# Adaptive-modulation stage reworked: one padded-window accumulation per layer, separate spread stage, layer 1 moved ahead of the first expert stage

A Trainium2 kernel in raw Bass, reviewed for correctness before it was run.

## The reference

~~~python
import math
import jax, jax.numpy as jnp
from jax import lax
import numpy as np
D_MODEL = 1024
BATCH = 1
SEQ = 512
DEPTH = 2
N_MIXERS = 2
N_CONV = (DEPTH + 1) // 2
N_ATTN = DEPTH // 2
CONV_WIDTH = 31
N_HEADS = 16
HEAD_DIM = D_MODEL // N_HEADS
BLOCK_Q = 128
PEER_HEADS = 8
PEER_DQ = 256
PEER_DQH = PEER_DQ // 2
N_KEYS = 128
N_EXPERTS = N_KEYS * N_KEYS
PEER_TOPK = 16
PEER_CHUNK = 128
ADA_CHUNKS = 6
EPS = 1e-6
kernel_name = 'hybrid_conv_stickbreak_peer_adaln'
def _rmsnorm(x, g):
    x32 = x.astype(jnp.float32)
    y = x32 * lax.rsqrt(jnp.mean(x32 * x32, axis=-1, keepdims=True) + EPS)
    return y.astype(x.dtype) * g
def _layernorm(x, g, b):
    x32 = x.astype(jnp.float32)
    mu = jnp.mean(x32, axis=-1, keepdims=True)
    var = jnp.mean(jnp.square(x32 - mu), axis=-1, keepdims=True)
    y = (x32 - mu) * lax.rsqrt(var + EPS)
    return y.astype(x.dtype) * g + b
def _conformer_conv(h, w_in, b_in, w_dw, b_dw, ln_g, ln_b, w_out, b_out):
    a, gate = jnp.split(h @ w_in + b_in, 2, axis=-1)
    u = a * jax.nn.sigmoid(gate)
    u = lax.conv_general_dilated(
        u, w_dw[:, None, :], window_strides=(1,),
        padding=[(CONV_WIDTH - 1, 0)],
        dimension_numbers=('NWC', 'WIO', 'NWC'),
        feature_group_count=D_MODEL) + b_dw
    u = jax.nn.silu(_layernorm(u, ln_g, ln_b))
    return u @ w_out + b_out
def _stick_breaking_attention(h, w_qkv, w_o):
    B, S, _ = h.shape
    qkv = (h @ w_qkv).reshape(B, S, 3, N_HEADS, HEAD_DIM)
    q = jnp.transpose(qkv[:, :, 0], (0, 2, 1, 3))
    k = jnp.transpose(qkv[:, :, 1], (0, 2, 1, 3))
    v = jnp.transpose(qkv[:, :, 2], (0, 2, 1, 3))
    scale = 1.0 / math.sqrt(HEAD_DIM)
    outs = []
    for blk in range(S // BLOCK_Q):
        q0 = blk * BLOCK_Q
        kend = q0 + BLOCK_Q
        qb = q[:, :, q0:kend]
        kb = k[:, :, :kend]
        vb = v[:, :, :kend]
        z = jnp.einsum('bhqd,bhkd->bhqk', qb, kb).astype(jnp.float32) * scale
        t_idx = q0 + jnp.arange(BLOCK_Q)[:, None]
        s_idx = jnp.arange(kend)[None, :]
        mask = s_idx < t_idx
        log_beta = jax.nn.log_sigmoid(z)
        log_1m = jnp.where(mask, -jax.nn.softplus(z), 0.0)
        log_w = log_beta + lax.cumsum(log_1m, axis=3, reverse=True) - log_1m
        a = jnp.where(mask, jnp.exp(log_w), 0.0).astype(vb.dtype)
        outs.append(jnp.einsum('bhqk,bhkd->bhqd', a, vb))
    o = jnp.concatenate(outs, axis=2)
    o = jnp.transpose(o, (0, 2, 1, 3)).reshape(B, S, N_HEADS * HEAD_DIM)
    return o @ w_o
def _peer(h, w_q, sub_keys, u_tab, v_tab):
    B, S, D = h.shape
    T = B * S
    hf = h.reshape(T, D)
    q = (hf @ w_q).reshape(T, PEER_HEADS, 2, PEER_DQH)
    s = jnp.einsum('thcd,hcnd->thcn', q, sub_keys).astype(jnp.float32)
    top_s, top_i = lax.top_k(s, PEER_TOPK)
    cand = (top_s[:, :, 0, :, None] + top_s[:, :, 1, None, :]).reshape(
        T, PEER_HEADS, PEER_TOPK * PEER_TOPK)
    best_s, best_c = lax.top_k(cand, PEER_TOPK)
    i1 = jnp.take_along_axis(top_i[:, :, 0], best_c // PEER_TOPK, axis=-1)
    i2 = jnp.take_along_axis(top_i[:, :, 1], best_c % PEER_TOPK, axis=-1)
    experts = i1 * N_KEYS + i2
    gates = jax.nn.softmax(best_s, axis=-1).astype(h.dtype)
    n_chunk = T // PEER_CHUNK
    hk = PEER_HEADS * PEER_TOPK
    xs = hf.reshape(n_chunk, PEER_CHUNK, D)
    es = experts.reshape(n_chunk, PEER_CHUNK, hk)
    gs = gates.reshape(n_chunk, PEER_CHUNK, hk)
    def chunk(args):
        xc, ec, gc = args
        u_sel = u_tab[ec]
        act = jax.nn.gelu(jnp.einsum('tkd,td->tk', u_sel, xc), approximate=False) * gc
        return jnp.einsum('tk,tkd->td', act, v_tab[ec])
    y = lax.map(chunk, (xs, es, gs))
    return y.reshape(B, S, D)
def setup_inputs(seed: int = 0) -> dict:
    key = jax.random.key(seed)
    ks = jax.random.split(key, 24)
    D = D_MODEL
    n = jax.random.normal
    f = jnp.float32
    inv = D ** -0.5
    return {
        'x': n(ks[0], (BATCH, SEQ, D), f),
        'c': n(ks[1], (BATCH, D), f),
        'ada_w': n(ks[2], (DEPTH, D, ADA_CHUNKS * D), f) * (0.5 * inv),
        'ada_b': n(ks[3], (DEPTH, ADA_CHUNKS * D), f) * 0.01,
        'norm_mix_g': 1.0 + 0.02 * n(ks[4], (DEPTH, D), f),
        'norm_ffn_g': 1.0 + 0.02 * n(ks[5], (DEPTH, D), f),
        'cv_w_in': n(ks[6], (N_CONV, D, 2 * D), f) * inv,
        'cv_b_in': n(ks[7], (N_CONV, 2 * D), f) * 0.01,
        'cv_w_dw': n(ks[8], (N_CONV, CONV_WIDTH, D), f) * CONV_WIDTH ** -0.5,
        'cv_b_dw': n(ks[9], (N_CONV, D), f) * 0.01,
        'cv_ln_g': 1.0 + 0.02 * n(ks[10], (N_CONV, D), f),
        'cv_ln_b': n(ks[11], (N_CONV, D), f) * 0.01,
        'cv_w_out': n(ks[12], (N_CONV, D, D), f) * inv,
        'cv_b_out': n(ks[13], (N_CONV, D), f) * 0.01,
        'sb_w_qkv': n(ks[14], (N_ATTN, D, 3 * N_HEADS * HEAD_DIM), f) * inv,
        'sb_w_o': n(ks[15], (N_ATTN, N_HEADS * HEAD_DIM, D), f) * (N_HEADS * HEAD_DIM) ** -0.5,
        'pk_w_q': n(ks[16], (DEPTH, D, PEER_HEADS * PEER_DQ), f) * inv,
        'pk_keys': n(ks[17], (DEPTH, PEER_HEADS, 2, N_KEYS, PEER_DQH), f) * PEER_DQH ** -0.5,
        'pk_u': n(ks[18], (DEPTH, N_EXPERTS, D), f) * inv,
        'pk_v': n(ks[19], (DEPTH, N_EXPERTS, D), f),
        'final_g': 1.0 + 0.02 * n(ks[20], (D,), f),
    }
def reference(x, c, ada_w, ada_b, norm_mix_g, norm_ffn_g, cv_w_in, cv_b_in, cv_w_dw,
              cv_b_dw, cv_ln_g, cv_ln_b, cv_w_out, cv_b_out, sb_w_qkv, sb_w_o,
              pk_w_q, pk_keys, pk_u, pk_v, final_g):
    c_act = jax.nn.silu(c)
    for i in range(DEPTH):
        mod = (c_act @ ada_w[i] + ada_b[i])[:, None, :]
        sh1, sc1, g1, sh2, sc2, g2 = jnp.split(mod, ADA_CHUNKS, axis=-1)
        h = _rmsnorm(x, norm_mix_g[i]) * (1.0 + sc1) + sh1
        j = i // N_MIXERS
        if i % N_MIXERS == 0:
            m = _conformer_conv(h, cv_w_in[j], cv_b_in[j], cv_w_dw[j], cv_b_dw[j],
                                cv_ln_g[j], cv_ln_b[j], cv_w_out[j], cv_b_out[j])
        else:
            m = _stick_breaking_attention(h, sb_w_qkv[j], sb_w_o[j])
        x = x + g1 * m
        h = _rmsnorm(x, norm_ffn_g[i]) * (1.0 + sc2) + sh2
        x = x + g2 * _peer(h, pk_w_q[i], pk_keys[i], pk_u[i], pk_v[i])
    return _rmsnorm(x, final_g)
_drawn_inputs = setup_inputs
def setup_inputs(seed=0):
    import zlib
    import numpy as np
    out = dict(_drawn_inputs(seed))
    spreads = {}
    factors = {'norm_mix_g': 2.736,
     'cv_b_in': 4.221,
     'cv_b_dw': 3.205,
     'cv_ln_g': 2.922,
     'cv_ln_b': 4.126,
     'cv_b_out': 3.014,
     'final_g': 2.939}
    for name, (base, spread) in spreads.items():
        noise = np.random.default_rng([zlib.crc32(name.encode()), seed]).standard_normal(out[name].shape)
        drawn = base * np.exp(spread * noise) if base else spread * noise
        out[name] = __import__('jax').numpy.asarray(drawn.astype(out[name].dtype))
    for name, factor in factors.items():
        out[name] = (out[name] * factor).astype(out[name].dtype)
    return out
~~~

## The kernel before

This version passed the check below.

Parts that the change does not touch are left out, as marked.

~~~python
from contextlib import ExitStack, contextmanager
import concourse.bass as bass
from concourse import mybir
F32 = mybir.dt.float32
I32 = mybir.dt.int32
U32 = mybir.dt.uint32
ALU = mybir.AluOpType
ACT = mybir.ActivationFunctionType
AX = mybir.AxisListType
P = 128
D = 1024
SEQ = 512
DEPTH = 2
KB = D // P
TILES = SEQ // P
HALF = 2 * P
WIDTH = 31
HEADS = 16
HD = D // HEADS
PAIRS = HEADS // 2
PH = 8
NK = 128
TOPK = 16
PICKS = PH * TOPK
EPS = 1e-6
LOWEST = -3.0e38
NC = 256
CHUNK = KB * NC
UR = 8
VR = 4
BATCH = 8
BATCHES = PICKS // BATCH
ROUNDS = 4
ROUND = NK // ROUNDS
GROUPS = ROUND
GROUP = HALF // GROUPS
PER_BATCH = NK // (2 * BATCHES)
EARLY = 5
COLS = {}
# ... lines 40 to 44 left out
N_COLS = _at
CHAIN = [("ada", 0, 0, 24),
         ("glu", 0, 0, 8), ("out", 0, 0, 4), ("pk", 0, 0, 8),
         ("glu", 0, 1, 8), ("out", 0, 1, 4), ("pk", 0, 1, 8),
         ("ada", 1, 0, 24),
         ("qkv", 1, 0, 12), ("out", 1, 0, 4), ("pk", 1, 0, 8),
         ("qkv", 1, 1, 12), ("out", 1, 1, 4), ("pk", 1, 1, 8)]
BASE = {}
_n = 0
for _s, _l, _h, _k in CHAIN:
    BASE[_s, _l, _h] = _n
    _n += _k
ADA_CHUNKS = 24
ADA_KEPT = 20
class Steps:
    def __init__(self, engine, sem, met):
        self.engine, self.sem, self.met, self.count, self.static = engine, sem, met, 0, 0
    def apart(self):
        self.engine.sem_inc(self.met, 1)
    def __call__(self, instruction):
        instruction.then_inc(self.sem, 1)
        self.count = self.count + 1
        self.static += 1
        self.engine.wait_ge(self.sem, self.count)
    def behind(self, instruction):
        instruction.then_inc(self.sem, 1)
        self.engine.wait_ge(self.sem, self.count)
        self.count = self.count + 1
        self.static += 1
    def settle(self):
        self.engine.wait_ge(self.sem, self.count)
    @contextmanager
    def loop(self, times, per):
# ... lines 78 to 83 left out
def build(nc, a, out):
    with ExitStack() as ctx:
        def sb(name, shape, dt=F32):
            return ctx.enter_context(nc.sbuf_tensor(name, shape, dt))
        def ps(name):
            return ctx.enter_context(nc.psum_tensor(name, [P, 512], F32))
        def sem(name):
            return ctx.enter_context(nc.semaphore(name))
# ... lines 92 to 96 left out
        v_rows = sb("v_rows", [P, VR, D])
        weights = sb("weights", [P, 2, CHUNK])
        h_rows = sb("h_rows", [P, 2, D])
        h_t = sb("h_t", [P, KB, HALF])
        scratch = sb("scratch", [P, 2 * D + 10 * NK])
        region = sb("region", [P, 2 * ROUND * HALF])
        cols = sb("cols", [P, N_COLS])
        mod_cols = sb("mod_cols", [P, 4, KB])
        c_act = sb("c_act", [P, KB])
        bias_row = sb("bias_row", [1, 2, NC])
        ident = sb("ident", [P, P])
        ones_mean = sb("ones_mean", [P, P])
        one_row = sb("one_row", [1, P])
        zero_row = sb("zero_row", [1, P])
        keep_past = sb("keep_past", [P, P])
        not_past = sb("not_past", [P, P])
        iota16 = sb("iota16", [P, TOPK])
        eps_col = sb("eps_col", [P, 1])
        sumsq = sb("sumsq", [P, 2])
        root = sb("root", [P, 2])
        rstd = sb("rstd", [P, 2])
        iota_keys = sb("iota_keys", [P, NK])
# ... lines 119 to 157 left out
        PAST = WIDTH - 1
        u_t = region[:, 0:KB * (PAST + HALF)].rearrange("p (k t) -> p k t", k=KB)
        c_t = region[:, 2288:4336].rearrange("p (k t) -> p k t", k=KB)
        c_sq = region[:, 4336:6384].rearrange("p (k t) -> p k t", k=KB)
        gate_sig = region[:, 6384:6896].rearrange("p (s t) -> p s t", s=2)
        ln_rstd = region[:, 6896:7152]
        b_out_row = region[:, 7168:8192]
        sh1_row = region[:, 0:1024]
        sc1_row = region[:, 1024:2048]
        g_ffn_row = region[:, 2048:3072]
        c_wide = region[:, 3072:4096].rearrange("p (k m) -> p k m", k=KB)
        final_row = region[:, 0:1024]
        gates_t = region[:, :].rearrange("p (g i t) -> p g i t", g=2, t=HALF)
        out_e = [ps(f"out_e{i}") for i in range(4)]
        acc = [ps("acc0"), ps("acc1")]
        mid = [ps("mid0"), ps("mid1")]
        zed = out_e[0:2]
        def col(name, i=None, n=1):
            at, size = COLS[name]
            return cols[:, at:at + size] if i is None else cols[:, bass.ds(i + at, n)]
        cols_in, x_in, b_out_in, g_ffn_in, final_in, keys_in = map(
            sem, ("cols_in", "x_in", "b_out_in", "g_ffn_in", "final_in", "keys_in"))
        consts_ready = sem("consts_ready")
        weights_in = [sem(f"weights_in{i}") for i in range(2)]
        bias_in = [sem(f"bias_in{i}") for i in range(2)]
        acc_full, acc_free = sem("acc_full"), sem("acc_free")
        c_silu_ready, c_wide_ready, cols_full, mod_ready = map(sem, ("c_silu_ready", "c_wide_ready", "cols_full", "mod_ready"))
        root_ready, rstd_ready, xn_ready, xn_t_full, h_t_ready, h_rows_ready = map(
            sem, ("root_ready", "rstd_ready", "xn_ready", "xn_t_full", "h_t_ready", "h_rows_ready"))
        sig_ready, conv_ready, mean_full, centred, squared, var_full, dev_ready, normed, silu_ready = map(
            sem, ("sig_ready", "conv_ready", "mean_full", "centred", "squared", "var_full", "dev_ready", "normed", "silu_ready"))
        scores_full, scores_ready = map(sem, ("scores_full", "scores_ready"))
        best_ready, exp_ready, picks_ready = map(sem, ("best_ready", "exp_ready", "picks_ready"))
        z_full, sigs_ready, a_ready, a_t_full, a_t_ready, o_full, o_ready = map(
            sem, ("z_full", "sigs_ready", "a_ready", "a_t_full", "a_t_ready", "o_full", "o_ready"))
        idx_staged = sem("idx_staged")
# ... lines 194 to 206 left out
        CREDIT = 2
        U_CREDIT, V_CREDIT = BATCH, BATCH
        def acc_done(stage, l, h):
            return CREDIT + BASE[stage, l, h] + {s[:3]: s[3] for s in CHAIN}[stage, l, h]
        def half_no(l, h):
            return 2 * l + h
        def norm_no(l, h, which, tt):
            return (half_no(l, h) * 2 + which) * 2 + tt
        N_NORMS = 4 * 2 * DEPTH
        PK = {(l, h): half_no(l, h) * 8 for l in range(DEPTH) for h in range(2)}
        block = ctx.enter_context(nc.Block())
        def dense_no(l, g, i=0):
            return (l * ROUNDS + g) * ROUND + i
        ORDER = [("ada", 0, 0), ("mix", 0, 0), ("sel", 0, 0), ("mix", 0, 1), ("sel", 0, 1), ("peer", 0),
                 ("ada", 1, 0), ("mix", 1, 0), ("sel", 1, 0), ("mix", 1, 1), ("sel", 1, 1), ("peer", 1), ("final",)]
        @block.sync
        def _(sp):
            sp.dma_start(cols[:, :], a["cols"]).then_inc(cols_in, 16)
            src = {("ada", l, 0): a[f"ada{l}"] for l in range(DEPTH)}
            for h in range(2):
                src |= {("glu", 0, h): a["w_in"], ("out", 0, h): a["w_out"], ("qkv", 1, h): a["w_qkv"],
                        ("out", 1, h): a["w_o"], ("pk", 0, h): a["pk0"], ("pk", 1, h): a["pk1"]}
            def tables(l):
                def block_in(i, s, first):
                    n = i + dense_no(l, 0)
                    sp.wait_ge(*((acc_full, BASE["pk", l, 1] + 7 + s) if first else (e_dots_full, n - 1)))
                    sp.dma_start(weights[:, s, 0:D], a["u_t"][bass.ds(i + l * NK, 1), :, :].rearrange("a p n -> p (a n)")
                                 ).then_inc(utab_in[s], 16)
                    if not first:
                        sp.wait_ge(vtab_used, n - 1)
                    sp.dma_start(weights[:, s, D:2 * D], a["pk_v"][bass.ds((i + l * NK) * NK, NK), :]).then_inc(vtab_in[s], 16)
                for s in range(2):
                    block_in(s, s, True)
                with sp.Fori(1, NK // 2) as i:
                    for s in range(2):
                        block_in(i * 2 + s, s, False)
            for at, (stage, l, h, count) in enumerate(CHAIN):
                base = BASE[stage, l, h]
                source = src[stage, l, h]
                before = CHAIN[at - 1][0] if at else None
                def load(i, s, free, value):
                    if free is not None:
                        sp.wait_ge(free, value)
                    sp.dma_start(weights[:, s, :], source[bass.ds(i, 1), :, :].rearrange("a p n -> p (a n)")
                                 ).then_inc(weights_in[s], 16)
                    if stage == "ada":
                        sp.dma_start(bias_row[0:1, s, :], a["ada_b"][l:l + 1, bass.ds(i * NC, NC)]).then_inc(bias_in[s], 16)
                for s in range(2):
                    if before is None:
                        load(s, s, None, 0)
                    elif stage == "ada":
                        load(s, s, vtab_used, dense_no(l, 0, s - 1))
                    else:
                        load(s, s, acc_full, base - 1 + s)
                if stage == "pk" and h == 0:
                    if l:
                        sp.wait_ge(u_used, 2 * l * PICKS + U_CREDIT)
                    sp.dma_start(sub_keys, a[f"keys{l}"]).then_inc(keys_in, 16)
                if stage == "ada":
                    if l == 0:
                        sp.dma_start(x[:, :, :], a["x"].rearrange("(t p) d -> p t d", p=P)).then_inc(x_in, 16)
                        sp.dma_start(b_out_row, a["b_out"].partition_broadcast(P)).then_inc(b_out_in, 16)
                    else:
                        sp.wait_ge(e_act_ready, NK)
                    sp.dma_start(g_ffn_row, a["g_ffn"][l, :].partition_broadcast(P)).then_inc(g_ffn_in, 16)
                with sp.Fori(1, count // 2) as i:
                    for s in range(2):
                        load(i * 2 + s, s, acc_full, i * 2 + (base - 1 + s))
                if stage == "pk" and h:
                    tables(l)
            sp.wait_ge(e_act_ready, DEPTH * NK)
            sp.dma_start(final_row, a["final_g"].partition_broadcast(P)).then_inc(final_in, 16)
            for t in range(TILES):
                sp.wait_ge(out_ready, t + 1)
                sp.dma_start(out[t * P:(t + 1) * P, :], x[:, t, :]).then_inc(stored, 16)
            sp.wait_ge(stored, 16 * TILES)
        @block.gpsimd
        def _(pool):
            steps = Steps(pool, pool_steps, pool_waits_met)
# ... lines 286 to 288 left out
            steps(nc.gpsimd.memset(keep_past[:, :], 1.0))
            steps(nc.gpsimd.affine_select(out=keep_past[:, :], in_=keep_past[:, :], compare_op=ALU.is_gt, fill=0.0,
                                          base=0, pattern=[[-1, P]], channel_multiplier=1))
            steps(nc.gpsimd.memset(not_past[:, :], 0.0))
            steps(nc.gpsimd.affine_select(out=not_past[:, :], in_=not_past[:, :], compare_op=ALU.is_gt, fill=1.0,
                                          base=0, pattern=[[-1, P]], channel_multiplier=1))
            steps(nc.gpsimd.iota(iota16[:, :], pattern=[[1, TOPK]], base=0, channel_multiplier=0,
                                 allow_small_or_imprecise_dtypes=True))
            steps(nc.gpsimd.memset(ones_mean[:, :], 1.0 / D))
            steps(nc.gpsimd.memset(one_row[:, :], 1.0))
            steps(nc.gpsimd.memset(zero_row[:, :], 0.0))
            steps(nc.gpsimd.iota(iota_keys[:, :], pattern=[[1, NK]], base=0, channel_multiplier=0,
                                 allow_small_or_imprecise_dtypes=True))
            nc.gpsimd.memset(eps_col[:, :], EPS).then_inc(consts_ready, 1)
            pool.sem_inc(u_used, U_CREDIT)
            pool.sem_inc(v_used, V_CREDIT)
            def stage_indices(q, b, par, dst):
                steps(nc.gpsimd.tensor_copy(idx_now[:, dst, par, :], pick_idx[:, q % 2, bass.ds(b * BATCH, BATCH)]))
            def u_row(q, b, par, r):
# ... lines 308 to 316 left out
            def indices(q, b, par, dst):
                pool.wait_ge(*((u_used, (b + q * BATCHES) * BATCH + (1 + U_CREDIT - BATCH)) if dst == 0 else
                               (v_used, (b + q * BATCHES) * BATCH + (1 + V_CREDIT - BATCH))))
                steps.apart()
# ... lines 321 to 342 left out
        def _(pe):
# ... lines 344 to 346 left out
            pe.wait_ge(consts_ready, 1)
            def chunks(stage, l, h, product):
                base = BASE[stage, l, h]
                count = {c[:3]: c[3] for c in CHAIN}[stage, l, h]
                with pe.Fori(0, count // 2) as i:
                    for s in range(2):
                        pe.wait_ge(weights_in[s], i * 16 + (base // 2 + 1) * 16)
                        pe.wait_ge(acc_free, i * 2 + (base + s + 1))
                        product(s, i).then_inc(acc_full, 1)
            def by_token(lhs):
                def product(s, i):
                    for tt in range(2):
                        for k in range(KB):
# ... lines 360 to 370 left out
            def norm(l, h, which):
                for tt in range(2):
                    n = norm_no(l, h, which, tt)
                    pe.wait_ge(xn_ready, n + 1)
                    if n:
                        pe.wait_ge(h_t_ready, n)
                    for g in range(2):
                        for j in range(4):
                            k = 4 * g + j
                            last = nc.tensor.transpose(mid[g][:, j * P:(j + 1) * P], xn[:, k * P:(k + 1) * P], ident[:, :])
                        last.then_inc(xn_t_full, 1)
            def ada(l):
                pe.wait_ge(c_wide_ready, l + 1)
                def product(s, i):
                    for k in range(KB):
                        nc.tensor.matmul(acc[s][:, 0:NC], c_wide[:, k, :], weights[:, s, k * NC:(k + 1) * NC],
                                         start=k == 0, stop=False)
                    pe.wait_ge(bias_in[s], i * 16 + (l * ADA_CHUNKS // 2 + 1) * 16)
                    return nc.tensor.matmul(acc[s][:, 0:NC], one_row[0:1, :], bias_row[0:1, s, :], start=False, stop=True)
                chunks("ada", l, 0, product)
                pe.wait_ge(acc_free, acc_done("ada", l, 0))
                for m, row in enumerate((sh1_row, sc1_row, sh2_row, sc2_row)):
                    for k in range(KB):
                        at = m * KB + k
                        last = nc.tensor.matmul(mid[0][:, at:at + 1], row[0:1, k * P:(k + 1) * P], one_row[0:1, 0:1],
                                                start=True, stop=True)
                last.then_inc(cols_full, 1)
            def conv(h):
                pe.wait_ge(h_t_ready, norm_no(0, h, 0, 1) + 1)
                chunks("glu", 0, h, by_channel)
                pe.wait_ge(conv_ready, h + 1)
                for k in range(KB):
                    last = nc.tensor.matmul(mid[0][:, 0:HALF], ones_mean[:, :], c_t[:, k, :], start=k == 0, stop=k == KB - 1)
                last.then_inc(mean_full, 1)
                pe.wait_ge(squared, h + 1)
                for k in range(KB):
                    last = nc.tensor.matmul(mid[1][:, 0:HALF], ones_mean[:, :], c_sq[:, k, :], start=k == 0, stop=k == KB - 1)
# ... lines 408 to 410 left out
            def attention(h):
                pe.wait_ge(h_t_ready, norm_no(1, h, 0, 1) + 1)
                with pe.Fori(0, 4) as i:
                    for s in range(2):
                        base = BASE["qkv", 1, h]
                        pe.wait_ge(weights_in[s], i * 16 + (base // 2 + 1) * 16)
                        pe.wait_ge(acc_free, i * 2 + (base + s + 1))
                        by_channel(s, i).then_inc(acc_full, 1)
                with pe.Fori(0, 2) as i:
                    for s in range(2):
                        base = BASE["qkv", 1, h] + 8
                        pe.wait_ge(weights_in[s], i * 16 + (base // 2 + 1) * 16)
                        pe.wait_ge(acc_free, i * 2 + (base + s + 1))
                        by_token(lambda k, tt: h_t[:, k, tt * P:(tt + 1) * P])(s, i).then_inc(acc_full, 1)
                pe.wait_ge(acc_free, acc_done("qkv", 1, h))
                def keys_seen(tt):
                    return (2 * h + tt + 1) * P
# ... lines 428 to 460 left out
            def select(l, h):
                pe.wait_ge(h_t_ready, norm_no(l, h, 1, 1) + 1)
                base = BASE["pk", l, h]
                pe.wait_ge(keys_in, 16 * (l + 1))
# ... lines 465 to 479 left out
                with pe.Fori(0, 3) as i:
                    project(i, 1)
                    score(0, i * 2)
                    pe.wait_ge(weights_in[0], i * 16 + (base // 2 + 2) * 16)
                    pe.wait_ge(acc_free, i * 2 + (base + 3))
                    by_channel(0, i).then_inc(acc_full, 1)
                    score(1, i * 2 + 1)
                project(3, 1)
                score(0, 6)
                score(1, 7)
            def peer(l):
                pe.wait_ge(picks_ready, 4 * (l + 1))
                for m in range(3):
# ... lines 493 to 508 left out
                def u_block(pair, s):
                    pe.wait_ge(utab_in[s], pair * 16 + (dense_no(l, 0) // 2 + 1) * 16)
                    n = pair * 2 + (dense_no(l, 0) + s)
                    if type(n) is not int or n >= 2:
                        pe.wait_ge(e_gelu_ready, n - 1)
                    for k in range(KB):
                        last = nc.tensor.matmul(acc[s][:, 0:HALF], weights[:, s, k * P:(k + 1) * P], h_t[:, k, :],
                                                start=k == 0, stop=k == KB - 1)
                    last.then_inc(e_dots_full, 1)
                def v_block(pair, s):
                    pe.wait_ge(vtab_in[s], pair * 16 + (dense_no(l, 0) // 2 + 1) * 16)
                    pe.wait_ge(e_act_ready, pair * 2 + (dense_no(l, 0) + s + 1))
                    for tt in range(2):
                        for c in range(2):
                            last = nc.tensor.matmul(out_e[2 * tt + c][:, :], e_act[:, s, tt * P:(tt + 1) * P],
                                                    weights[:, s, D + c * 512:D + (c + 1) * 512], start=False, stop=False)
                    last.then_inc(vtab_used, 1)
                with pe.Fori(0, GROUPS // 2) as i:
                    for s in range(2):
# ... lines 528 to 538 left out
                u_block(NK // 2 - 1, 1)
                v_block(NK // 2 - 1, 0)
                v_block(NK // 2 - 1, 1)
                for c in range(4):
                    last = nc.tensor.matmul(out_e[c][:, :], zero_row[0:1, :], zero_row[0:1, 0:1].to_broadcast([1, 512]), start=False, stop=True)
                last.then_inc(e_out_full, 1)
            for what, *at in ORDER:
                if what == "ada":
                    ada(at[0])
                elif what == "mix":
                    norm(at[0], at[1], 0)
                    conv(at[1]) if at[0] == 0 else attention(at[1])
                elif what == "sel":
                    norm(at[0], at[1], 1)
                    select(*at)
                elif what == "peer":
                    peer(at[0])
        @block.scalar
        def _(act):
            steps = Steps(act, act_steps, None)
            act.wait_ge(consts_ready, 1)
            act.wait_ge(cols_in, 16)
            nc.scalar.activation(c_act[:, :], col("c"), ACT.Silu).then_inc(c_silu_ready, 1)
            def roots(n, t, xn_free):
                if xn_free:
# ... lines 564 to 568 left out
            def scaled(t):
                nc.scalar.activation(xn[:, :], x[:, t, :], ACT.Copy, scale=rstd[:, t % 2:t % 2 + 1]).then_inc(xn_ready, 1)
            def norm(l, h, which):
                if which:
                    act.wait_ge(acc_free, acc_done("out", l, h))
                elif l == 0:
                    act.wait_ge(x_in, 16)
                else:
                    act.wait_ge(x_peer, 4)
                act.wait_ge(mod_ready, l + 1)
                for tt in range(2):
                    n = norm_no(l, h, which, tt)
# ... lines 581 to 586 left out
                    for g in range(2):
                        act.wait_ge(xn_t_full, 2 * n + g + 1)
                        for j in range(4):
                            k = 4 * g + j
                            last = nc.scalar.activation(h_t[:, k, tt * P:(tt + 1) * P], mid[g][:, j * P:(j + 1) * P], ACT.Identity,
                                                        scale=mod_cols[:, 2 * which + 1, k:k + 1],
                                                        bias=mod_cols[:, 2 * which, k:k + 1])
                    last.then_inc(h_t_ready, 1)
            def conv(h):
                base = BASE["glu", 0, h]
                with act.Fori(0, 4) as i:
                    for s in range(2):
                        act.wait_ge(acc_full, i * 2 + (base + s + 1))
                        nc.scalar.activation(gate_sig[:, s, :], acc[s][:, HALF:2 * HALF], ACT.Sigmoid,
                                             bias=col("b_in", i * 2 + (KB + s))).then_inc(sig_ready, 1)
                act.wait_ge(centred, h + 1)
                nc.scalar.activation(c_sq[:, :, :], c_t[:, :, :], ACT.Square).then_inc(squared, 1)
                act.wait_ge(var_full, h + 1)
                nc.scalar.activation(ln_rstd, mid[1][:, 0:HALF], ACT.Sqrt, bias=eps_col[:, :]).then_inc(dev_ready, 1)
                act.wait_ge(normed, h + 1)
                for k in range(KB):
                    last = nc.scalar.activation(c_t[:, k, :], c_t[:, k, :], ACT.Silu, scale=col("ln_g", k), bias=col("ln_b", k))
                last.then_inc(silu_ready, 1)
            def attention(h):
                base = BASE["qkv", 1, h]
                for kind in range(3):
                    with act.Fori(0, 2) as i:
                        for s in range(2):
                            act.wait_ge(acc_full, i * 2 + (base + 4 * kind + s + 1))
                            two = acc[s][:, :].rearrange("p (c t) -> p c t", c=2)
                            if kind == 0:
# ... lines 618 to 650 left out
            def select(l, h):
# ... lines 652 to 654 left out
                def take_q(i, s):
                    act.wait_ge(acc_full, i + (base + 1))
                    nc.scalar.activation(qs[:, s, :], acc[s][:, :], ACT.Copy).then_inc(acc_free, 1)
                def take_scores(i, s):
                    act.wait_ge(scores_full, i + (PK[l, h] + 1))
                    nc.scalar.activation(scores[:, :, bass.ds(i * (2 * NK), 2 * NK)],
                                         mid[s][:, :].rearrange("p (t n) -> p t n", t=2), ACT.Copy).then_inc(scores_ready, 1)
                take_q(0, 0)
                with act.Fori(0, 3) as i:
# ... lines 664 to 675 left out
            def row_gelu(q, b):
                act.wait_ge(dots_ready, b + (q * BATCHES + 1))
                at = bass.ds(b * BATCH, BATCH)
                nc.scalar.activation(acts[:, at], dots[:, at], ACT.Gelu).then_inc(gelu_ready, 1)
            def peer(l):
                act.wait_ge(picks_t_full, l + 1)
                nc.scalar.activation(pick_t[:, 0:2, :].rearrange("p m t -> p (m t)"), mid[0][:, :], ACT.Copy)
                nc.scalar.activation(pick_t[:, 2, :], mid[1][:, 0:HALF], ACT.Copy).then_inc(picks_t_ready, 1)
                def take_gates(g, i, s):
                    act.wait_ge(gates_full, i * 2 + ((l * ROUNDS + g) * GROUPS + s + 1))
# ... lines 686 to 692 left out
                for g in range(ROUNDS):
                    q, first = 2 * l + g // 2, g % 2 * (BATCHES // 2)
                    if g:
                        act.wait_ge(e_act_ready, dense_no(l, g))
                    def blocks(b):
                        for n in range(PER_BATCH):
                            act.wait_ge(e_dots_full, b * PER_BATCH + (dense_no(l, g) + n + 1))
                            nc.scalar.activation(e_act[:, n % 2, :], acc[n % 2][:, 0:HALF], ACT.Gelu).then_inc(e_gelu_ready, 1)
                            if g + 1 < ROUNDS:
                                take_gates(g + 1, b * (PER_BATCH // 2) + n // 2, n % 2)
# ... lines 703 to 706 left out
                    else:
# ... lines 708 to 711 left out
                        if q % 2 == 0:
                            row_gelu(q + 1, 0)
            def final():
                act.wait_ge(x_peer, 2 * TILES)
                for t in range(TILES):
                    if t % 2 == 0:
                        roots((N_NORMS + t) // 2, t, (out_ready, t) if t else None)
                    else:
                        act.wait_ge(out_ready, t)
                    scaled(t)
            for what, *at in ORDER:
                if what == "mix":
                    norm(at[0], at[1], 0)
                    if at == [0, 1]:
                        exps(0, 0)
                    conv(at[1]) if at[0] == 0 else attention(at[1])
                elif what == "sel":
                    norm(at[0], at[1], 1)
                    select(*at)
                    if at[1]:
                        exps(*at)
# ... lines 733 to 737 left out
        def _(dve):
            steps = Steps(dve, dve_steps, dve_waits_met)
            tt_op, ts_op = nc.vector.tensor_tensor, nc.vector.tensor_scalar
            stt_op = nc.vector.scalar_tensor_tensor
            dve.wait_ge(consts_ready, 1)
            dve.wait_ge(cols_in, 16)
            def reciprocal_root(n):
                dve.wait_ge(root_ready, n + 1)
                nc.vector.reciprocal(rstd[:, :], root[:, :]).then_inc(rstd_ready, 1)
            def ada(l):
                if l == 0:
                    dve.wait_ge(c_silu_ready, 1)
                nc.vector.tensor_copy(c_wide, c_act[:, :].unsqueeze(2).to_broadcast([P, KB, P])).then_inc(c_wide_ready, 1)
                if l:
                    dve.wait_ge(h_t_ready, norm_no(0, 1, 1, 1) + 1)
                base = BASE["ada", l, 0]
                for first, count, rows in ((0, 8, region[:, 0:2 * D]), (8, 12, mod_rows[:, :]), (20, 4, g2_row[:, :])):
                    with dve.Fori(0, count // 2) as i:
                        for s in range(2):
                            dve.wait_ge(acc_full, i * 2 + (base + first + s + 1))
                            nc.vector.tensor_copy(rows[:, bass.ds(i * (2 * NC) + s * NC, NC)], acc[s][:, 0:NC]).then_inc(acc_free, 1)
                dve.wait_ge(cols_full, l + 1)
                dve.wait_ge(acc_free, acc_done("ada", l, 0))
                four = mid[0][:, 0:4 * KB].rearrange("p (m k) -> p m k", m=4)
                at = l * KB
                steps(nc.vector.tensor_copy(mod_cols[:, :, :], four))
                for m, gain in ((1, "g_mix"), (3, "g_ffn")):
                    steps(stt_op(out=mod_cols[:, m, :], in0=mod_cols[:, m, :], scalar=1.0, in1=col(gain, at, KB),
                                 op0=ALU.add, op1=ALU.mult))
                if l == 0:
                    dve.wait_ge(b_out_in, 16)
                    steps(tt_op(b_out_row, b_out_row, g1_row, ALU.mult))
                dve.wait_ge(g_ffn_in, 16 * (l + 1))
                stt_op(out=sc2_row, in0=sc2_row, scalar=1.0, in1=g_ffn_row, op0=ALU.add, op1=ALU.mult).then_inc(mod_ready, 1)
                dve.wait_ge(mod_ready, l + 1)
            def norm(l, h, which):
                reciprocal_root(norm_no(l, h, which, 0) // 2)
                if which and h == 0:
                    for tt in range(2):
                        n = norm_no(l, h, which, tt)
                        dve.wait_ge(xn_ready, n + 1)
                        steps(tt_op(h_rows[:, tt, :], xn[:, :], sc2_row, ALU.mult))
                        tt_op(h_rows[:, tt, :], h_rows[:, tt, :], sh2_row, ALU.add).then_inc(h_rows_ready, 1)
            def residual(l, h):
                base = BASE["out", l, h]
                with steps.loop(2, 2) as i:
                    for s in range(2):
                        dve.wait_ge(acc_full, i * 2 + (base + s + 1))
                        at = bass.ds(i * (2 * NC) + s * NC, NC)
                        both = y_tmp[:, :].rearrange("p (t n) -> p t n", t=2)
                        steps(tt_op(both, acc[s][:, :].rearrange("p (t n) -> p t n", t=2),
                                    g1_row[:, at].unsqueeze(1).to_broadcast([P, 2, NC]), ALU.mult))
                        to = x[:, 2 * h:2 * h + 2, at]
                        tt_op(to, to, both, ALU.add).then_inc(acc_free, 1)
                        dve.wait_ge(acc_free, i * 2 + (base + CREDIT + s + 1))
            def conv(h):
                past = u_t[:, :, 0:PAST]
                if h == 0:
                    steps(nc.vector.memset(past, 0.0))
                else:
                    steps(nc.vector.tensor_copy(past, u_t[:, :, HALF:HALF + PAST]))
                dve.wait_ge(xn_ready, norm_no(0, h, 0, 1) + 1)
                for tt in range(2):
                    steps(tt_op(x[:, 2 * h + tt, :], x[:, 2 * h + tt, :], b_out_row, ALU.add))
                base = BASE["glu", 0, h]
                with steps.loop(4, 2 * WIDTH) as i:
                    for s in range(2):
                        dve.wait_ge(acc_full, i * 2 + (base + s + 1))
                        dve.wait_ge(sig_ready, i * 2 + (h * KB + s + 1))
                        row = i * (2 * (PAST + HALF)) + (s * (PAST + HALF) + PAST)
                        stt_op(out=region[:, bass.ds(row, HALF)], in0=acc[s][:, 0:HALF], scalar=col("b_in", i * 2 + s),
                               in1=gate_sig[:, s, :], op0=ALU.add, op1=ALU.mult).then_inc(acc_free, 1)
                    dve.wait_ge(acc_free, i * 2 + (base + CREDIT + 2))
                    for j in range(WIDTH):
                        for s in range(2):
# ... lines 813 to 823 left out
                wide = [P, KB, HALF]
                tt_op(c_t, c_t, mid[0][:, 0:HALF].unsqueeze(1).to_broadcast(wide), ALU.subtract).then_inc(centred, 1)
                dve.wait_ge(dev_ready, h + 1)
                steps(nc.vector.reciprocal(ln_rstd, ln_rstd))
                tt_op(c_t, c_t, ln_rstd.unsqueeze(1).to_broadcast(wide), ALU.mult).then_inc(normed, 1)
                residual(0, h)
            def attention(h):
# ... lines 831 to 933 left out
            def add_peer(source, t, c):
                half = slice(c * 512, (c + 1) * 512)
                steps(tt_op(y_tmp[:, :], source, g2_row[:, half], ALU.mult))
                steps(tt_op(x[:, t, half], x[:, t, half], y_tmp[:, :], ALU.add))
            def peer(l):
                dve.wait_ge(picks_t_ready, l + 1)
                def hots(g, i, s):
# ... lines 941 to 957 left out
                for g in range(ROUNDS):
                    q, first = 2 * l + g // 2, g % 2 * (BATCHES // 2)
                    if g % 2 == 0:
                        steps(nc.vector.memset(y[:, :], 0.0))
                    dve.wait_ge(gates_ready, (l * ROUNDS + g + 1) * GROUPS + CREDIT)
                    def four(b, after):
                        weigh(q, b + first)
                        for n in range(PER_BATCH):
                            dve.wait_ge(e_gelu_ready, b * PER_BATCH + (dense_no(l, g) + n + 1))
                            tt_op(e_act[:, n % 2, :], e_act[:, n % 2, :],
                                  region[:, bass.ds(b * (PER_BATCH * HALF) + (g % 2 * ROUND + n) * HALF, HALF)], ALU.mult
                                  ).then_inc(e_act_ready, 1)
                            if g + 1 < ROUNDS:
                                hots(g + 1, b * (PER_BATCH // 2) + n // 2, n % 2)
# ... lines 972 to 992 left out
                dve.sem_inc(x_peer, 4)
            def final():
                dve.wait_ge(final_in, 16)
                for t in range(TILES):
                    if t % 2 == 0:
                        reciprocal_root((N_NORMS + t) // 2)
                    dve.wait_ge(xn_ready, N_NORMS + t + 1)
                    tt_op(x[:, t, :], xn[:, :], final_row, ALU.mult).then_inc(out_ready, 1)
            for what, *at in ORDER:
                if what == "ada":
                    ada(at[0])
                elif what == "mix":
                    if at[1] == 0:
                        norm(at[0], 0, 0)
                    conv(at[1]) if at[0] == 0 else attention(at[1])
                elif what == "sel":
                    norm(at[0], at[1], 1)
                    select(*at)
                elif what == "peer":
                    peer(at[0])
                elif what == "final":
                    final()
def kernel(**inputs):
# ... lines 1016 to 1042 left out
    for name, array in arrays.items():
        array = np.ascontiguousarray(array)
        feeds[f"in_{name}"] = array
        aps[name] = nc.dram_tensor(f"in_{name}", array.shape, mybir.dt.from_np(array.dtype), kind="ExternalInput").ap()
    out = nc.dram_tensor("out", (SEQ, D), F32, kind="ExternalOutput").ap()
# ... lines 1048 to 1051 left out
~~~

## The change

The modulation vector is built as a [24, 256] block in one PSUM bank. For chunk i, a sliding window over a zero-padded `c_pad` places c in column i, so all 24 chunks accumulate into their own rows. ScalarE evacuates the block once and VectorE adds the bias. A new `spread` step then uses identity and one-hot matmuls to turn the block into per-channel columns and partition-broadcast rows. Because the block needs only one bank and a small SBUF tile, layer 1's modulation weights can be consumed before layer 0's expert stage, leaving only the cheap spread after it.

~~~diff
--- before.py
+++ after.py
@@ -54,9 +54,9 @@
 for _s, _l, _h, _k in CHAIN:
     BASE[_s, _l, _h] = _n
     _n += _k
 ADA_CHUNKS = 24
-ADA_KEPT = 20
+SH1, SC1, G1, SH2, SC2, G2 = range(0, ADA_CHUNKS, D // NC)
 class Steps:
     def __init__(self, engine, sem, met):
         self.engine, self.sem, self.met, self.count, self.static = engine, sem, met, 0, 0
     def apart(self):
@@ -102,12 +102,13 @@
         region = sb("region", [P, 2 * ROUND * HALF])
         cols = sb("cols", [P, N_COLS])
         mod_cols = sb("mod_cols", [P, 4, KB])
         c_act = sb("c_act", [P, KB])
-        bias_row = sb("bias_row", [1, 2, NC])
+        c_pad = sb("c_pad", [P, KB, 2 * ADA_CHUNKS - 1])
+        ada_rows = sb("ada_rows", [ADA_CHUNKS, NC])
+        ada_bias = sb("ada_bias", [ADA_CHUNKS, NC])
         ident = sb("ident", [P, P])
         ones_mean = sb("ones_mean", [P, P])
-        one_row = sb("one_row", [1, P])
         zero_row = sb("zero_row", [1, P])
         keep_past = sb("keep_past", [P, P])
         not_past = sb("not_past", [P, P])
         iota16 = sb("iota16", [P, TOPK])
@@ -164,25 +165,27 @@
         b_out_row = region[:, 7168:8192]
         sh1_row = region[:, 0:1024]
         sc1_row = region[:, 1024:2048]
         g_ffn_row = region[:, 2048:3072]
-        c_wide = region[:, 3072:4096].rearrange("p (k m) -> p k m", k=KB)
         final_row = region[:, 0:1024]
         gates_t = region[:, :].rearrange("p (g i t) -> p g i t", g=2, t=HALF)
         out_e = [ps(f"out_e{i}") for i in range(4)]
         acc = [ps("acc0"), ps("acc1")]
         mid = [ps("mid0"), ps("mid1")]
         zed = out_e[0:2]
+        wide = out_e + acc + mid
         def col(name, i=None, n=1):
             at, size = COLS[name]
             return cols[:, at:at + size] if i is None else cols[:, bass.ds(i + at, n)]
         cols_in, x_in, b_out_in, g_ffn_in, final_in, keys_in = map(
             sem, ("cols_in", "x_in", "b_out_in", "g_ffn_in", "final_in", "keys_in"))
         consts_ready = sem("consts_ready")
         weights_in = [sem(f"weights_in{i}") for i in range(2)]
-        bias_in = [sem(f"bias_in{i}") for i in range(2)]
+        bias_in = sem("bias_in")
         acc_full, acc_free = sem("acc_full"), sem("acc_free")
-        c_silu_ready, c_wide_ready, cols_full, mod_ready = map(sem, ("c_silu_ready", "c_wide_ready", "cols_full", "mod_ready"))
+        c_silu_ready, c_pad_ready, ada_full, ada_taken, ada_ready, cols_full, rows_full, mod_ready, rows_ready = map(
+            sem, ("c_silu_ready", "c_pad_ready", "ada_full", "ada_taken", "ada_ready", "cols_full", "rows_full", "mod_ready",
+                  "rows_ready"))
         root_ready, rstd_ready, xn_ready, xn_t_full, h_t_ready, h_rows_ready = map(
             sem, ("root_ready", "rstd_ready", "xn_ready", "xn_t_full", "h_t_ready", "h_rows_ready"))
         sig_ready, conv_ready, mean_full, centred, squared, var_full, dev_ready, normed, silu_ready = map(
             sem, ("sig_ready", "conv_ready", "mean_full", "centred", "squared", "var_full", "dev_ready", "normed", "silu_ready"))
@@ -216,21 +219,21 @@
         PK = {(l, h): half_no(l, h) * 8 for l in range(DEPTH) for h in range(2)}
         block = ctx.enter_context(nc.Block())
         def dense_no(l, g, i=0):
             return (l * ROUNDS + g) * ROUND + i
-        ORDER = [("ada", 0, 0), ("mix", 0, 0), ("sel", 0, 0), ("mix", 0, 1), ("sel", 0, 1), ("peer", 0),
-                 ("ada", 1, 0), ("mix", 1, 0), ("sel", 1, 0), ("mix", 1, 1), ("sel", 1, 1), ("peer", 1), ("final",)]
+        ORDER = [("ada", 0), ("spread", 0), ("mix", 0, 0), ("sel", 0, 0), ("mix", 0, 1), ("sel", 0, 1), ("ada", 1), ("peer", 0),
+                 ("spread", 1), ("mix", 1, 0), ("sel", 1, 0), ("mix", 1, 1), ("sel", 1, 1), ("peer", 1), ("final",)]
         @block.sync
         def _(sp):
             sp.dma_start(cols[:, :], a["cols"]).then_inc(cols_in, 16)
             src = {("ada", l, 0): a[f"ada{l}"] for l in range(DEPTH)}
             for h in range(2):
                 src |= {("glu", 0, h): a["w_in"], ("out", 0, h): a["w_out"], ("qkv", 1, h): a["w_qkv"],
                         ("out", 1, h): a["w_o"], ("pk", 0, h): a["pk0"], ("pk", 1, h): a["pk1"]}
-            def tables(l):
+            def tables(l, before):
                 def block_in(i, s, first):
                     n = i + dense_no(l, 0)
-                    sp.wait_ge(*((acc_full, BASE["pk", l, 1] + 7 + s) if first else (e_dots_full, n - 1)))
+                    sp.wait_ge(*((acc_full, before - 1 + s) if first else (e_dots_full, n - 1)))
                     sp.dma_start(weights[:, s, 0:D], a["u_t"][bass.ds(i + l * NK, 1), :, :].rearrange("a p n -> p (a n)")
                                  ).then_inc(utab_in[s], 16)
                     if not first:
                         sp.wait_ge(vtab_used, n - 1)
@@ -248,33 +251,35 @@
                     if free is not None:
                         sp.wait_ge(free, value)
                     sp.dma_start(weights[:, s, :], source[bass.ds(i, 1), :, :].rearrange("a p n -> p (a n)")
                                  ).then_inc(weights_in[s], 16)
-                    if stage == "ada":
-                        sp.dma_start(bias_row[0:1, s, :], a["ada_b"][l:l + 1, bass.ds(i * NC, NC)]).then_inc(bias_in[s], 16)
                 for s in range(2):
                     if before is None:
                         load(s, s, None, 0)
-                    elif stage == "ada":
-                        load(s, s, vtab_used, dense_no(l, 0, s - 1))
+                    elif stage == "qkv" and h == 0:
+                        load(s, s, vtab_used, l * NK - 1 + s)
                     else:
                         load(s, s, acc_full, base - 1 + s)
                 if stage == "pk" and h == 0:
                     if l:
                         sp.wait_ge(u_used, 2 * l * PICKS + U_CREDIT)
                     sp.dma_start(sub_keys, a[f"keys{l}"]).then_inc(keys_in, 16)
                 if stage == "ada":
+                    if l:
+                        sp.wait_ge(ada_ready, l)
+                    sp.dma_start(ada_bias[:, :], a["ada_b"][l, :].rearrange("(i n) -> i n", n=NC)).then_inc(bias_in, 16)
                     if l == 0:
                         sp.dma_start(x[:, :, :], a["x"].rearrange("(t p) d -> p t d", p=P)).then_inc(x_in, 16)
                         sp.dma_start(b_out_row, a["b_out"].partition_broadcast(P)).then_inc(b_out_in, 16)
-                    else:
-                        sp.wait_ge(e_act_ready, NK)
+                if (stage, h) == ("ada", 0) and l == 0 or (stage, h) == ("qkv", 0):
+                    if l:
+                        sp.wait_ge(e_act_ready, l * NK)
                     sp.dma_start(g_ffn_row, a["g_ffn"][l, :].partition_broadcast(P)).then_inc(g_ffn_in, 16)
                 with sp.Fori(1, count // 2) as i:
                     for s in range(2):
                         load(i * 2 + s, s, acc_full, i * 2 + (base - 1 + s))
-                if stage == "pk" and h:
-                    tables(l)
+                if CHAIN[at] == ("ada", 1, 0, ADA_CHUNKS) or at == len(CHAIN) - 1:
+                    tables(l, base + count) if stage == "pk" else tables(l - 1, base + count)
             sp.wait_ge(e_act_ready, DEPTH * NK)
             sp.dma_start(final_row, a["final_g"].partition_broadcast(P)).then_inc(final_in, 16)
             for t in range(TILES):
                 sp.wait_ge(out_ready, t + 1)
@@ -294,9 +299,8 @@
                                           base=0, pattern=[[-1, P]], channel_multiplier=1))
             steps(nc.gpsimd.iota(iota16[:, :], pattern=[[1, TOPK]], base=0, channel_multiplier=0,
                                  allow_small_or_imprecise_dtypes=True))
             steps(nc.gpsimd.memset(ones_mean[:, :], 1.0 / D))
-            steps(nc.gpsimd.memset(one_row[:, :], 1.0))
             steps(nc.gpsimd.memset(zero_row[:, :], 0.0))
             steps(nc.gpsimd.iota(iota_keys[:, :], pattern=[[1, NK]], base=0, channel_multiplier=0,
                                  allow_small_or_imprecise_dtypes=True))
             nc.gpsimd.memset(eps_col[:, :], EPS).then_inc(consts_ready, 1)
@@ -379,23 +383,36 @@
                             k = 4 * g + j
                             last = nc.tensor.transpose(mid[g][:, j * P:(j + 1) * P], xn[:, k * P:(k + 1) * P], ident[:, :])
                         last.then_inc(xn_t_full, 1)
             def ada(l):
-                pe.wait_ge(c_wide_ready, l + 1)
-                def product(s, i):
+                pe.wait_ge(c_pad_ready, 1)
+                base = BASE["ada", l, 0]
+                pe.wait_ge(acc_free, base + CREDIT)
+                for i in range(ADA_CHUNKS):
+                    pe.wait_ge(weights_in[i % 2], (base + i) // 2 * 16 + 16)
+                    window = ADA_CHUNKS - 1 - i
                     for k in range(KB):
-                        nc.tensor.matmul(acc[s][:, 0:NC], c_wide[:, k, :], weights[:, s, k * NC:(k + 1) * NC],
-                                         start=k == 0, stop=False)
-                    pe.wait_ge(bias_in[s], i * 16 + (l * ADA_CHUNKS // 2 + 1) * 16)
-                    return nc.tensor.matmul(acc[s][:, 0:NC], one_row[0:1, :], bias_row[0:1, s, :], start=False, stop=True)
-                chunks("ada", l, 0, product)
-                pe.wait_ge(acc_free, acc_done("ada", l, 0))
-                for m, row in enumerate((sh1_row, sc1_row, sh2_row, sc2_row)):
-                    for k in range(KB):
-                        at = m * KB + k
-                        last = nc.tensor.matmul(mid[0][:, at:at + 1], row[0:1, k * P:(k + 1) * P], one_row[0:1, 0:1],
-                                                start=True, stop=True)
+                        last = nc.tensor.matmul(acc[0][0:ADA_CHUNKS, 0:NC], c_pad[:, k, window:window + ADA_CHUNKS],
+                                                weights[:, i % 2, k * NC:(k + 1) * NC], start=i + k == 0,
+                                                stop=i == ADA_CHUNKS - 1 and k == KB - 1)
+                    last.then_inc(acc_full, 1)
+            def spread(l):
+                pe.wait_ge(ada_ready, l + 1)
+                if l:
+                    pe.wait_ge(x_peer, 4 * l)
+                for c in range(2):
+                    last = nc.tensor.matmul(mid[0][:, c * ADA_CHUNKS:(c + 1) * ADA_CHUNKS], ada_rows[:, c * P:(c + 1) * P],
+                                            ident[0:ADA_CHUNKS, 0:ADA_CHUNKS], start=True, stop=True)
                 last.then_inc(cols_full, 1)
+                for m, first in enumerate((G1, SH2, SC2, G2)):
+                    for c in range(D // NC):
+                        to = wide[2 * m + c // 2][:, c % 2 * NC:(c % 2 + 1) * NC]
+                        pick = ident[0:ADA_CHUNKS, first + c:first + c + 1].to_broadcast([ADA_CHUNKS, P])
+                        if m == 3 and c == 0:
+                            pe.wait_ge(mod_ready, l + 1)
+                        last = nc.tensor.matmul(to, pick, ada_rows[:, :], start=True, stop=True)
+                        if c % 2:
+                            last.then_inc(rows_full, 1)
             def conv(h):
                 pe.wait_ge(h_t_ready, norm_no(0, h, 0, 1) + 1)
                 chunks("glu", 0, h, by_channel)
                 pe.wait_ge(conv_ready, h + 1)
@@ -544,8 +561,10 @@
                 last.then_inc(e_out_full, 1)
             for what, *at in ORDER:
                 if what == "ada":
                     ada(at[0])
+                elif what == "spread":
+                    spread(at[0])
                 elif what == "mix":
                     norm(at[0], at[1], 0)
                     conv(at[1]) if at[0] == 0 else attention(at[1])
                 elif what == "sel":
@@ -718,10 +737,17 @@
                         roots((N_NORMS + t) // 2, t, (out_ready, t) if t else None)
                     else:
                         act.wait_ge(out_ready, t)
                     scaled(t)
+            def ada(l):
+                act.wait_ge(acc_full, BASE["ada", l, 0] + ADA_CHUNKS)
+                nc.scalar.activation(ada_rows[:, :], acc[0][0:ADA_CHUNKS, 0:NC], ACT.Copy).then_inc(ada_taken, 1)
+                act.wait_ge(ada_taken, l + 1)
+                act.sem_inc(acc_free, ADA_CHUNKS)
             for what, *at in ORDER:
-                if what == "mix":
+                if what == "ada":
+                    ada(at[0])
+                elif what == "mix":
                     norm(at[0], at[1], 0)
                     if at == [0, 1]:
                         exps(0, 0)
                     conv(at[1]) if at[0] == 0 else attention(at[1])
@@ -746,31 +772,34 @@
                 nc.vector.reciprocal(rstd[:, :], root[:, :]).then_inc(rstd_ready, 1)
             def ada(l):
                 if l == 0:
                     dve.wait_ge(c_silu_ready, 1)
-                nc.vector.tensor_copy(c_wide, c_act[:, :].unsqueeze(2).to_broadcast([P, KB, P])).then_inc(c_wide_ready, 1)
-                if l:
-                    dve.wait_ge(h_t_ready, norm_no(0, 1, 1, 1) + 1)
-                base = BASE["ada", l, 0]
-                for first, count, rows in ((0, 8, region[:, 0:2 * D]), (8, 12, mod_rows[:, :]), (20, 4, g2_row[:, :])):
-                    with dve.Fori(0, count // 2) as i:
-                        for s in range(2):
-                            dve.wait_ge(acc_full, i * 2 + (base + first + s + 1))
-                            nc.vector.tensor_copy(rows[:, bass.ds(i * (2 * NC) + s * NC, NC)], acc[s][:, 0:NC]).then_inc(acc_free, 1)
+                    steps(nc.vector.memset(c_pad[:, :, :], 0.0))
+                    nc.vector.tensor_copy(c_pad[:, :, ADA_CHUNKS - 1:ADA_CHUNKS], c_act[:, :].unsqueeze(2)).then_inc(c_pad_ready, 1)
+                dve.wait_ge(ada_taken, l + 1)
+                dve.wait_ge(bias_in, 16 * (l + 1))
+                tt_op(ada_rows[:, :], ada_rows[:, :], ada_bias[:, :], ALU.add).then_inc(ada_ready, 1)
+            def spread(l):
                 dve.wait_ge(cols_full, l + 1)
-                dve.wait_ge(acc_free, acc_done("ada", l, 0))
-                four = mid[0][:, 0:4 * KB].rearrange("p (m k) -> p m k", m=4)
+                columns = mid[0][:, 0:2 * ADA_CHUNKS].rearrange("p (c m k) -> p m k c", c=2, m=6)
+                for to, m in ((0, 0), (2, 3)):
+                    for r in range(2):
+                        steps(nc.vector.tensor_copy(mod_cols[:, to + r, :].rearrange("p (k c) -> p k c", c=2), columns[:, m + r]))
                 at = l * KB
-                steps(nc.vector.tensor_copy(mod_cols[:, :, :], four))
-                for m, gain in ((1, "g_mix"), (3, "g_ffn")):
-                    steps(stt_op(out=mod_cols[:, m, :], in0=mod_cols[:, m, :], scalar=1.0, in1=col(gain, at, KB),
-                                 op0=ALU.add, op1=ALU.mult))
+                steps(stt_op(out=mod_cols[:, 1, :], in0=mod_cols[:, 1, :], scalar=1.0, in1=col("g_mix", at, KB),
+                             op0=ALU.add, op1=ALU.mult))
+                stt_op(out=mod_cols[:, 3, :], in0=mod_cols[:, 3, :], scalar=1.0, in1=col("g_ffn", at, KB),
+                       op0=ALU.add, op1=ALU.mult).then_inc(mod_ready, 1)
+                rows = [g1_row, sh2_row, sc2_row, g2_row]
+                for i in range(8):
+                    dve.wait_ge(rows_full, 8 * l + i + 1)
+                    nc.vector.tensor_copy(rows[i // 2][:, i % 2 * 512:(i % 2 + 1) * 512], wide[i][:, :]).then_inc(rows_ready, 1)
+                dve.wait_ge(rows_ready, 8 * (l + 1))
                 if l == 0:
                     dve.wait_ge(b_out_in, 16)
                     steps(tt_op(b_out_row, b_out_row, g1_row, ALU.mult))
                 dve.wait_ge(g_ffn_in, 16 * (l + 1))
-                stt_op(out=sc2_row, in0=sc2_row, scalar=1.0, in1=g_ffn_row, op0=ALU.add, op1=ALU.mult).then_inc(mod_ready, 1)
-                dve.wait_ge(mod_ready, l + 1)
+                steps(stt_op(out=sc2_row, in0=sc2_row, scalar=1.0, in1=g_ffn_row, op0=ALU.add, op1=ALU.mult))
             def norm(l, h, which):
                 reciprocal_root(norm_no(l, h, which, 0) // 2)
                 if which and h == 0:
                     for tt in range(2):
@@ -1000,8 +1029,10 @@
                     tt_op(x[:, t, :], xn[:, :], final_row, ALU.mult).then_inc(out_ready, 1)
             for what, *at in ORDER:
                 if what == "ada":
                     ada(at[0])
+                elif what == "spread":
+                    spread(at[0])
                 elif what == "mix":
                     if at[1] == 0:
                         norm(at[0], 0, 0)
                     conv(at[1]) if at[0] == 0 else attention(at[1])
~~~

## The check

The check is the build for the chip, then a run in the instruction-level simulator with its race detector on. The run must end, and the outputs must be finite and agree with the reference within bounds. The ways it can end:

A. it passes
B. a data race: two accesses to the same memory (SBUF, PSUM or DRAM) that nothing orders, a PSUM bank conflict among them
C. a semaphore race: a wait that different increments can meet, or an increment or clear that is not ordered with a wait and can change what the wait sees
D. deadlock or hang: instructions wait on each other for ever, whether the build finds the cycle, the simulator stops, or the run times out
E. NaN or inf turns up in an output or on the way
F. wrong values: finite, but they differ from the reference by more than the check allows
G. a read of memory that was never written or still holds another tile's data, or an access out of bounds
H. the build refuses the kernel: no space, an operand or instruction that the hardware rules do not allow, or a check of the builder such as low-precision accumulation
I. the chip stops the program with an error

## The review, before the run

**Window arithmetic.** `c_pad` is [P, 8, 47] and only column 23 is nonzero. With `window = ADA_CHUNKS - 1 - i`, the slice's nonzero column is 23 - (23 - i) = i, and the largest slice end is 47. There is one `start` (`i + k == 0`) and one `stop`, and nothing else touches `acc[0]` in between. The memset goes through `steps`, so the column copy follows it, and `c_pad_ready` orders PE.

**Columns.** `mid[0][p, c*24+i]` holds mod[i*256 + c*128 + p]. With i = 4m + kk, the channel block is 2kk + c, which matches `"p (c m k) -> p m k c"` written into `"p (k c)"`. Sources 0, 1, 3, 4 land in `mod_cols` 0..3, as `norm` reads them.

**Rows.** The stationary operand is a broadcast identity column, so every output partition gets `ada_rows[first + c]`. Bank 2m + c//2 matches `rows[i // 2]`. `rows_full` rises 8 times per layer against waits of `8 * l + i + 1`.

**Semaphore counts.**
- `acc_full` rises 24 times per ada. ScalarE's `act.sem_inc(acc_free, ADA_CHUNKS)` restores the count, so after ada 0 `acc_free` is 26 and glu's first wait is 25. After ada 1 it is 90 and qkv's first wait is 89.
- Layer 1 has base 64. PE waits for `acc_free` 66, meaning every `take_q` is done.
- `weights_in` waits are 16 per pair from base//2, matching the unchanged load order.
- `tables(0, 88)` waits for `acc_full` 87 and 88, the last uses of slots 0 and 1. The qkv loads wait for `vtab_used` 127 and 128.

**`acc[0]` between ada 1 and peer 0.** `u_block` for n = 0 has no `e_gelu_ready` wait, so something else must order ScalarE's read first. ScalarE waits for `ada_taken` before entering its `peer`. VectorE also waits for `ada_taken` before its `peer`, which feeds PE through picks and gates. That closes it.

**Earlier `mod_ready`.** It now fires before the row banks and `g_ffn_row` have been read. ScalarE may begin `norm`, but `scaled` needs `rstd`. VectorE issues that reciprocal only after `dve.wait_ge(rows_ready, 8 * (l + 1))` and the stepped `sc2_row` update. PE's transposes into `mid` need `xn_ready`, so they follow all eight copies. Later users of `region`, `acc` and `out_e` follow too.

**`mid[0]` reuse inside spread.** `pe.wait_ge(mod_ready, l + 1)` holds the G2 matmul until the column reads are over. VectorE signals before waiting for any row, so there is no cycle.

**Layer 1 spread.** `pe.wait_ge(x_peer, 4 * l)` follows VectorE's reads of `out_e` and its waits on `gates_ready` and `e_gelu_ready`, so all eight banks are free. The removed `h_t_ready` wait guarded `mod_cols`. PE passes the same count in `select(0, 1)` before raising `cols_full`, so the order survives.

**New buffers.** ScalarE overwrites `ada_rows` for layer 1 after `acc_full` 88, which follows PE's layer 0 spread reads. The second `ada_bias` load waits for `ada_ready`. `g_ffn_row` is reloaded after `e_act_ready` 128.

**Deadlock.** Ada 1 needs weights, `acc_full` and the finished selection. SP issues all its chunks before `tables(0)`, and PE, ScalarE and VectorE all run it before peer 0. ScalarE's `exps(0, 1)` needs VectorE's selection, which precedes VectorE's own ada.

**Scope.** `wide` is also a local inside VectorE's `conv`, but that does not shadow the list seen in `spread`. ScalarE has no spread branch and needs none.

**Numerics.** Products with 0 and 1 in fp32 lose nothing here, and the bias addition only moves to VectorE.

**Least trust.** SBUF space comes first: +1504, +1024 and +1024 bytes against -2048 and -512, a net growth of 992 bytes per partition. The Trainium skill's SBUF page gives about 208 KiB usable, and the visible tensors already fill most of it. The zero-step stationary operand and any use of `one_row` in omitted lines come next.

Chances: A 80%, B 5%, C 2%, D 3%, E 1%, F 2%, G 1%, H 5%, I 1%.

Forecast: A

## The result

The version passed the check.

## Why

The build, the simulator run with its race detector and the comparison all passed. No earlier failing try is shown, so every slip below is reasoned from the code and not run.

**Window.** `c_pad` is 47 columns wide and zero except column 23. The slice for chunk i starts at 23 - i, so c lands in the slice's column i, which is output row i. The other 23 rows of the block receive zeros. Only `start=i + k == 0` opens the bank. A start at `k == 0` of every chunk would have discarded the earlier rows.

**Loader order.** PE runs ada 1 before peer 0, so SP must load ada 1's chunks before the expert tables. It does: `tables(0, 88)` is called after the ada 1 loop and waits for `acc_full` 87 and 88, the last uses of the two weight slots. If the call had stayed after the pk stage of layer 0, SP would have waited for `e_dots_full` while PE waited earlier in its order for ada 1 weights, and neither could move.

The `g_ffn_row` load had to move as well. It waits for `e_act_ready` 128, which needs all of layer 0's tables. Left in the ada 1 block it would have stopped SP before those tables were issued. Left there without the wait, the row would have been overwritten by the writes of `gates_t`, which shares `region`, before `spread(1)` read it.

**Counts.** ada 0 starts at `acc_free` 2 and ends at 26. ada 1 waits for 66 and ends at 90. The first products of glu and qkv then wait for 25 and 89. Forgetting `act.sem_inc(acc_free, ADA_CHUNKS)` would have left the next product waiting for ever.

**acc banks in spread.** SC2 rows go to `acc[0]` and `acc[1]`, but `acc_free` does not record VectorE's reads of them. At 26, the first glu wait is already met. What holds PE back is longer. VectorE waits for `dve.wait_ge(rows_ready, 8 * (l + 1))` before its norm issues `rstd`. `xn_ready` and `h_t_ready` follow from that, and PE waits for `h_t_ready` before the product. A consumer placed without that norm would have raced.

**mid[0] inside spread.** The columns are read from the bank that G2 later fills. PE waits `pe.wait_ge(mod_ready, l + 1)` first. VectorE raises `mod_ready` before it waits for any row, so there is no cycle. Raising it on the last step, as the old code did, would have deadlocked: `wide[6]`, the seventh row bank, needs `mod_ready`, and VectorE would have been waiting for that bank.

**Layer 1 buffers.** `g2_row` is still read by `add_peer` in the expert stage, so for layer 1 the compact `ada_rows` is produced early and the rows are not. `spread(1)` comes after `pe.wait_ge(x_peer, 4 * l)`. ScalarE overwrites `ada_rows` only after `acc_full` 88, which PE reaches after its layer 0 spread reads.

**Space.** The change adds 1504 + 1024 + 1024 bytes per partition and drops 2048 + 512, a net 992. The build accepted it.

**Not settled.** The full chain from ScalarE's read of `acc[0]` in ada 1 to the first `u_block` passes through lines left out above. So does the wait that ties `scaled` to `rstd`. The pass supports both but does not exhibit them. The time gained is not shown either.

## On a chip

No chip run is shown. The simulator pass leaves open how the chip handles the zero-step stationary operand `pick`, and whether its fp32 products with 0 and 1 come out exact. The Trainium skill's PSUM page says a 24-row output sets written-bits on all 32 partitions of its quadrant, which looks harmless because the visible later writers of `acc` open with a start flag.

## The review in hindsight

The forecast was right. What decided it was working the counts with numbers (26 and 90 for `acc_free`, 87 and 88 for `tables`) and following the early `mod_ready` to the `rows_ready` wait that precedes the reciprocal. That second step closes the most exposed place, because `acc_free` alone would let PE back into `acc`.

Two statements were firmer than the code allows. For `acc[0]` before peer 0, the review says VectorE's `peer` "feeds PE through picks and gates". PE's visible wait is on `picks_ready`. Its raises are in lines left out above; if they belong to VectorE's selection, as the name suggests, they come before VectorE's ada 1 in program order and order nothing about ScalarE's read. The firmer route runs from ScalarE's `picks_t_ready`, raised after its own ada, through VectorE's `hots` to the gates, and its PE end lies in lines left out above.

"The visible tensors already fill most of it" is loose: the large visible tensors come to about 125 KiB of the roughly 208 KiB usable, and other allocations are in lines left out above. The net growth of 992 bytes was computed correctly.

The deadlock paragraph could also have named the moved `e_act_ready` wait, since leaving it in the ada block would have stopped the loader.

## What to carry to other kernels

When a stage moves earlier in one engine's order, move its loads in the loader's order too, and check every wait that the loader meets before the next stage's data. Where a bank is borrowed outside its usual free-count, name the chain that stops its next writer, because the count itself may already be met. When a ready signal is raised earlier than before, list everything it used to cover and find a new line that orders each item.
